# A change to a kernel

A Trainium2 kernel in raw Bass. Each change is traced through the code before it is run; then its result is given, and at the end why.

## The inputs

From the reference program:

~~~python
D_MODEL = 1024
BATCH = 1
SEQ = 256
DEPTH = 2
CHUNK = 64
N_META = 16
NORM_EPS = 1e-6
HEAD_DIM = 64
MIX_WIDTH = D_MODEL
ATTN_HEADS = MIX_WIDTH // 2 // HEAD_DIM
KV_HEADS = ATTN_HEADS // 4
Q_PER_KV = ATTN_HEADS // KV_HEADS
ATTN_Q = ATTN_HEADS * HEAD_DIM
ATTN_KV = KV_HEADS * HEAD_DIM
ATTN_COLS = ATTN_Q + 2 * ATTN_KV
WINDOW = 128
WINDOW_CHUNKS = WINDOW // CHUNK
RWKV_HEADS = MIX_WIDTH // 4 // HEAD_DIM
RWKV_W = RWKV_HEADS * HEAD_DIM
W_RANK = 64
A_RANK = 64
G_RANK = 128
RWKV_COLS = 3 * RWKV_W + W_RANK + A_RANK + G_RANK
GN_EPS = 64e-5
CONV_CH = MIX_WIDTH - ATTN_Q - RWKV_W
CONV_K = 31
CONV_COLS = 2 * CONV_CH
IN_COLS = ATTN_COLS + RWKV_COLS + CONV_COLS
PEER_HEADS = 8
N_KEYS = 128
N_EXPERTS = N_KEYS * N_KEYS
PEER_TOPK = 16
PEER_QDIM = 256
PEER_HALF = PEER_QDIM // 2
PEER_BLOCK = 256
kernel_name = "hymba_rwkv7_conformer_swa_peer_trunk"
_drawn_inputs = setup_inputs
def setup_inputs(seed: int = 0) -> dict:
    key = jax.random.key(seed)
    ks = iter(jax.random.split(key, 40))
    nrm = lambda shape, scale: jax.random.normal(next(ks), shape, jnp.float32) * scale
    return {
        "x": nrm((BATCH, SEQ, D_MODEL), 1.0),
        "meta": nrm((N_META, D_MODEL), 1.0),
        "norm1_g": 1.0 + nrm((DEPTH, D_MODEL), 0.02),
        "w_in": nrm((DEPTH, D_MODEL, IN_COLS), D_MODEL ** -0.5),
        "q_norm_g": 1.0 + nrm((DEPTH, HEAD_DIM), 0.02),
        "k_norm_g": 1.0 + nrm((DEPTH, HEAD_DIM), 0.02),
        "attn_sinks": nrm((DEPTH, ATTN_HEADS), 0.5),
        "rwkv_mu": 0.5 + nrm((DEPTH, RWKV_COLS), 0.2),
        "rwkv_w0": -1.0 + nrm((DEPTH, RWKV_W), 0.5),
        "rwkv_w_lora": nrm((DEPTH, W_RANK, RWKV_W), 0.1),
        "rwkv_a0": nrm((DEPTH, RWKV_W), 0.1),
        "rwkv_a_lora": nrm((DEPTH, A_RANK, RWKV_W), 0.5 * A_RANK ** -0.5),
        "rwkv_g_lora": nrm((DEPTH, G_RANK, RWKV_W), G_RANK ** -0.5),
        "rwkv_k_k": 0.85 + nrm((DEPTH, RWKV_W), 0.05),
        "rwkv_k_a": 1.0 + nrm((DEPTH, RWKV_W), 0.05),
        "rwkv_r_k": nrm((DEPTH, RWKV_HEADS, HEAD_DIM), 0.1),
        "rwkv_gn_g": 1.0 + nrm((DEPTH, RWKV_W), 0.02),
        "rwkv_gn_b": nrm((DEPTH, RWKV_W), 0.02),
        "conv_w": nrm((DEPTH, CONV_K, CONV_CH), CONV_K ** -0.5),
        "conv_b": nrm((DEPTH, CONV_CH), 0.02),
        "conv_ln_g": 1.0 + nrm((DEPTH, CONV_CH), 0.02),
        "conv_ln_b": nrm((DEPTH, CONV_CH), 0.02),
        "w_out": nrm((DEPTH, MIX_WIDTH, D_MODEL), 0.5 * MIX_WIDTH ** -0.5),
        "norm2_g": 1.0 + nrm((DEPTH, D_MODEL), 0.02),
        "peer_wq": nrm((DEPTH, D_MODEL, PEER_HEADS * PEER_QDIM), D_MODEL ** -0.5),
        "peer_keys": nrm((DEPTH, PEER_HEADS, 2, N_KEYS, PEER_HALF), PEER_HALF ** -0.5),
        "peer_u": nrm((DEPTH, N_EXPERTS, D_MODEL), D_MODEL ** -0.5),
        "peer_v": nrm((DEPTH, N_EXPERTS, D_MODEL), PEER_HEADS ** -0.5),
    }
def setup_inputs(seed=0):
    import zlib
    import numpy as np
    out = dict(_drawn_inputs(seed))
    spreads = {}
    factors = {'q_norm_g': 3.131,
     'k_norm_g': 3.554,
     'rwkv_k_k': 21.988,
     'rwkv_gn_b': 2.805,
     'conv_ln_b': 2.776,
     'attn_sinks': 64.0}
    for name, (base, spread) in spreads.items():
        noise = np.random.default_rng([zlib.crc32(name.encode()), seed]).standard_normal(out[name].shape)
        drawn = base * np.exp(spread * noise) if base else spread * noise
        out[name] = __import__('jax').numpy.asarray(drawn.astype(out[name].dtype))
    for name, factor in factors.items():
        out[name] = (out[name] * factor).astype(out[name].dtype)
    return out
~~~

## The kernel

This version passes the check below. Parts that the changes do not touch are left out, as marked.

~~~python
from contextlib import ExitStack
import numpy as np
import concourse.bass as bass
from concourse import mybir
ALU = mybir.AluOpType
ACT = mybir.ActivationFunctionType
AX = mybir.AxisListType
F32 = mybir.dt.float32
F32R = mybir.dt.float32r
U32 = mybir.dt.uint32
P = 128
D = 1024
DC = D // P
SEQ = 256
NMETA = 16
T = SEQ + NMETA
DEPTH = 2
HD = 64
NORM_EPS = 1e-6
GN_EPS = 64e-5
CHUNK = 64
ZR, ZCU, ZCG, ZQ, ZK, ZV = 0, 8, 10, 12, 16, 17
NZ = 18
NR = 8
RWKV = (6, 7, 2, 3, 4, 5, 0, 1)
LORA_AT, KK_AT, RK_AT = 5, 8, 13
NOUT = D // P
NCH = -(-T // CHUNK)
PAD = NCH * CHUNK - T
TP = NCH * CHUNK
LEVELS = (1, 2, 4, 8, 16, 32)
CONV_K = 31
CPAD = CONV_K - 1
AH = 8
PH = 8
NKEYS = 128
TOPK = 16
NQ = PH * 2
TILES = ((0, NMETA), (NMETA, P), (NMETA + P, P))
NT = len(TILES)
NEG = -3.0e38
FAR = 1.0e30
VEC = dict(norm1=(0, 8), norm2=(8, 8), qg=(16, 1), kg=(17, 1), mu=(18, 8), w0=(26, 2), a0=(28, 2), k_k=(30, 2),
           k_a=(32, 2), r_k=(34, 2), gn_g=(36, 2), gn_b=(38, 2), conv_b=(40, 2), ln_g=(42, 2), ln_b=(44, 2),
           conv_w=(46, 2 * CONV_K), sink=(46 + 2 * CONV_K, AH))
NVEC = 46 + 2 * CONV_K + AH
RES = dict(ident=(0, P), ones=(P, P), iota=(2 * P, P), norm_eps=(3 * P, 1), gn_eps=(3 * P + 1, 1), fold=(3 * P + 2, 32))
NRES = 3 * P + 34
MIX = {}
NMIX = 0
for _name, _n in (("blk", P), ("mask4", 4 * CHUNK), ("id2", CHUNK), ("negm1", CHUNK), ("negm1T", CHUNK),
                  ("mT", (len(LEVELS) - 1) * CHUNK), ("keep", TP), ("distM", NMETA), ("distA", 144), ("distB", 208)):
    MIX[_name] = (NMIX, _n)
    NMIX += _n
NL = 6
NH = 4
UN = 12
AHEAD = 3
NPROJ = NZ + NOUT + NQ
NU0 = NPROJ
NV0 = NU0 + NKEYS
NW = NV0 + NKEYS
NP = NV0 + AHEAD
NLV = NW - NP
OHT = 4
UB = 4
PEEL = 2 * UB
NEXP = NKEYS * NKEYS
NG = 32
TG = T - NG
REP = P // NG
SLOTS = PH * TOPK // REP
ROWS = 5
TAIL = 2
ARENA = P * (T - NG) + 2 * D
DOT_AT = [3 + 7 * m // 4 for m in range(SLOTS)]
SUM_AT = [64 + 7 * m // 4 for m in range(SLOTS)]
GELU_AT = 60
class Layer:
    def __init__(self, l):
        self.last = l == DEPTH - 1
        self.t0 = NMETA if self.last else 0
        self.nt = T - self.t0
        self.nd = self.nt - NG
        self.steps = self.nd // OHT
        self.split = NKEYS - self.steps
        self.quiet = self.split - 4
        self.tiles = [x for x in TILES if x[0] >= self.t0]
        assert self.split % UB == 0 and self.steps % UB == 0
def times(eng, n0, n1, body):
    whole = (n1 - n0) // UN
    if whole:
        with eng.Fori(0, whole) as it:
            for n in range(n0, n0 + UN):
                body(n, it)
    for n in range(n0 + whole * UN, n1):
        body(n, 0)
LAYERS = [Layer(l) for l in range(DEPTH)]
G0 = [sum(LAYERS[m].steps for m in range(l)) for l in range(DEPTH + 1)]
HM0 = [sum(LAYERS[m].steps - 1 for m in range(l)) for l in range(DEPTH + 1)]
GATE_BANKS = (0, 5)
HALF = D // 2
BLOCKS = ((0, 0), (1, 0), (0, 1), (1, 1))
EQ_BANK, IOTA_BANK = 6, 7
PACK = 4
PACKED = TILES[0]
SCN = [[1 if x == PACKED else 4 for x in L.tiles] for L in LAYERS]
SC0 = [sum(sum(SCN[m]) for m in range(l)) for l in range(DEPTH)]
A0 = [sum(2 * len(LAYERS[m].tiles) for m in range(l)) for l in range(DEPTH + 1)]
KEYS_OF = (NMETA, 144, 208)
V_TILES = (("z", 0, P, (0, 0)), ("z", P, 16, (0, 1)), ("vcat", 0, P, (1, 0)), ("vcat", P, 80, (1, 1)))
Q2_AT = [(1, 0, 0, T), (2, 0, 0, T), (7, 0, 0, T), (0, 0, 0, T), (1, T, 0, 512 - T), (2, T, 512 - T, 2 * T - 512)]
WU, WU_DVE = ((0, 2, 3), (2, 2, 4), (4, 1, 7)), 4
YB = ((0, 4, 6), (4, 1, 4))
HALVES = (slice(0, HD), slice(HD, P))
WARM = dict(first=36, norm=14)
SQ_DVE = 6
PE_STEPS = 7
REQUESTS = 6
SLOPES = [2.0 ** (-8.0 * (h + 1) / AH) for h in range(AH)]
# ... lines 121 to 129 left out
    def put(name, a):
        a = np.asarray(a, np.float32)
        mix[:a.shape[0], MIX[name][0]:MIX[name][0] + MIX[name][1]] = a.reshape(a.shape[0], -1)
# ... lines 133 to 135 left out
    both = lambda a: np.concatenate([a, a], 0)
# ... lines 137 to 144 left out
    def dist(q0, keys):
        q = q0 + np.arange(P)[:, None]
        k = np.asarray(keys)[None]
        qc, kc = (q - NMETA) // CHUNK, (k - NMETA) // CHUNK
        ok = (k < NMETA) | ((kc <= qc) & (kc >= qc - 1))
        return np.where(ok, np.abs(q - k), FAR)
# ... lines 151 to 154 left out
    def __init__(self, eng, sem):
        self.eng, self.sem, self.n = eng, sem, 0
    def __call__(self, ins):
        ins.then_inc(self.sem, 1)
        self.n = self.n + 1
        self.eng.wait_ge(self.sem, self.n)
class Arena:
    def __init__(self, tensor, start=0):
        self.t, self.at = tensor, start
    def take(self, n, parts=P):
        a = self.t[0:parts, self.at:self.at + n]
        self.at += n
        assert self.at <= self.t.shape[1], self.at
        return a
def splits(n):
    return [(a, min(P, n - a)) for a in range(0, n, P)]
def bc(ap, axis, n):
    a = ap.unsqueeze(axis)
    shape = list(a.shape)
    shape[axis] = n
    return a.broadcast_to(shape)
def trunk(nc, h0, vec, res_c, mix_c, lora_c, keys_c, w_c, u_c, v_c, ur_c, out):
    with ExitStack() as ctx:
        def sb(name, cols, dt=F32, parts=P):
            return ctx.enter_context(nc.sbuf_tensor(name, [parts, cols], dt))
        def twice(raw, low, cols):
            with nc.sbuf_tensor(raw, [P, cols], F32) as a:
                pass
            return a, sb(low, cols, F32R)
        def sem(name):
            return ctx.enter_context(nc.semaphore(name))
# ... lines 186 to 195 left out
        zero_t = sb("zeros", P + 2)
        arena_t = sb("arena", ARENA)
        ps = ctx.enter_context(nc.psum_tensor("ps", [P, 8, 512], F32))
# ... lines 199 to 210 left out
        def act_pair(L, i):
            return act_both[:, i % UB, 0:L.nd], act_both[:, i % UB, L.nd:2 * L.nd]
# ... lines 213 to 220 left out
        def res(name):
            a, n = RES[name]
            return res_t[:, a:a + n]
        ident, ones, iota, fold = res("ident"), res("ones"), res("iota"), res("fold")
        def vcol(l, name, i=0, parts=slice(0, P)):
            a = VEC[name][0] + i
            return vecs[parts, l, a:a + 1]
        A = Arena(arena_t)
# ... lines 229 to 236 left out
        def two(n=T):
            return A.take(2 * n).rearrange("p (j t) -> p j t", j=2)
# ... lines 239 to 268 left out
        ti, tt_, xm = (a.rearrange("p j (c t) -> p j c t", c=NCH) for a in (be, ka, t3))
# ... lines 270 to 274 left out
        Z = Arena(z_t)
# ... lines 276 to 285 left out
        C = Arena(pq_t)
# ... lines 287 to 300 left out
        def mix(name, parts=P):
            a, n = MIX[name]
            return mix_m[0:parts, a:a + n]
# ... lines 304 to 310 left out
        s_zero = sem("zeros_set")
# ... lines 312 to 343 left out
        s_ti = sem("inverse_ready")
# ... lines 345 to 347 left out
        s_up = sem("update_in_psum")
# ... lines 349 to 403 left out
        def after(steps):
            next(steps, None)
        def groups(l):
            for i, (s, q) in enumerate((s, q) for s in range(NT) if TILES[s] in LAYERS[l].tiles for q in range(2)):
                yield A0[l] + i, s, q, KEYS_OF[s], kcat if s == 2 else qn[:, 4, :]
        def high_of(l, n):
            at = (l * NW + n) % NH * D
            return whi_t[:, at:at + D]
        def low_of(l, n, t):
            at = (l * NW + n) % NL * D
            return t[:, at:at + D]
# ... lines 415 to 423 left out
            def load(l, n, src, it=0):
                slot = (l * NW + n) % NL
                if l or n >= NL:
                    sp.wait_ge(s_use, l * NW + n - NL + 1 + UN * it)
                sp.dma_start(wraw_t[:, slot * D:(slot + 1) * D], src).then_inc(s_w[slot], 16)
# ... lines 429 to 439 left out
                sp.wait_ge(s_xn, (2 * l + 2) * DC)
                sp.dma_start(keys.rearrange("p m n -> p (m n)"), keys_c[l]).then_inc(s_keys, 16)
                for first, src in ((NU0, u_c), (NV0, v_c)):
                    times(sp, first, first + NKEYS, lambda n, it: load(l, n, src[l, UN * it + n - first], it))
            for b, (tt, hh) in enumerate(BLOCKS):
                sp.wait_ge(s_don[b % 2], b // 2 + 1)
                sp.dma_start(out[tt * P:(tt + 1) * P, hh * HALF:(hh + 1) * HALF],
                             done_t[:, b * HALF:(b + 1) * HALF]).then_inc(s_out, 16)
            sp.wait_ge(s_out, 16 * len(BLOCKS))
        @block.gpsimd
        def _(pool):
            nc.gpsimd.memset(zero_t[:, :], 0.0).then_inc(s_zero, 1)
            g = nc.gpsimd
            link = Link(pool, s_gl)
            def low(l, n, it=0):
                pool.wait_ge(s_hi, l * NW + n + 1 + UN * it)
                g.tensor_tensor(low_of(l, n, wlo_t), low_of(l, n, wraw_t), high_of(l, n).bitcast(F32),
                                ALU.subtract).then_inc(s_lo, 1)
            def lows(l, n0, n1):
                times(pool, n0, n1, lambda n, it: low(l, n, it))
            for l in range(DEPTH):
                lows(l, 0 if l == 0 else AHEAD, NZ + AHEAD)
                pool.wait_ge(s_ea, l * (NZ + NQ) + ZQ)
                link(g.memset(cu[:, :, 0:CPAD], 0.0))
                link(g.tensor_tensor(cu[:, :, CPAD:CPAD + T], z[:, ZCU:ZCU + 2, 1:T + 1], cacc[:, :, :], ALU.mult))
                for k in range(CONV_K):
                    for j in range(2):
                        dst = cacc if k == 0 else ctmp
                        ins = g.tensor_scalar(dst[:, j, :], cu[:, j, k:k + T], vcol(l, "conv_w", j * CONV_K + k),
                                              vcol(l, "conv_b", j) if k == 0 else None, ALU.mult,
                                              *((ALU.add,) if k == 0 else ()))
                        if j == 0:
                            ins.then_inc(s_gl, 1)
                            link.n += 1
                        else:
                            link(ins)
                    if k:
                        ins = g.tensor_tensor(cacc[:, :, :], cacc[:, :, :], ctmp[:, :, :], ALU.add)
                        link(ins) if k < CONV_K - 1 else ins.then_inc(s_conv, 1)
                lows(l, NZ + AHEAD, NP)
                pool.wait_ge(s_ix, l + 1)
                pool.wait_ge(s_use, l * NW + NV0)
                pool.wait_ge(s_gm, G0[l + 1])
                for k in range(2 * SLOTS):
                    n = 2 * SLOTS * l + k
                    if n >= ROWS:
                        pool.wait_ge(s_rf, n - ROWS + 1)
                    g.indirect_dma_start(
                        rows[n % ROWS], None, tables[k // SLOTS],
                        bass.IndirectOffsetOnAxis(g_idx[:, k % SLOTS:k % SLOTS + 1], 0)).then_inc(s_row[n % ROWS], 16)
                if l < DEPTH - 1:
                    for n in range(AHEAD):
                        low(l + 1, n)
        @block.scalar
        def _(act):
            link = Link(act, s_al)
            req = [0]
            done = [0]
            def asked():
                req[0] += 1
                act.wait_ge(s_ar, req[0])
            def root(a, pieces=None, scale=1.0, eps=0.0):
                for dst, src in pieces or ((a, a),):
                    ins = nc.scalar.activation(dst, src, ACT.Sqrt, scale=scale, bias=eps)
                return ins
            def rsqrt(a, pieces=None, scale=1.0, eps=0.0):
                for dst, src in pieces or ((a, a),):
                    ins = nc.scalar.activation(dst, src, ACT.Ln, scale=scale, bias=eps)
                link(ins)
                return nc.scalar.activation(a, a, ACT.Exp, scale=-0.5)
            def norm_scale(l, k):
                act.wait_ge(s_ss, 2 * l + k + 1)
                root(var, ((var, ps[:, 0, 0:T]),), 1.0 / D, res("norm_eps")).then_inc(s_rs, 1)
            def high(l, n, it=0):
                if n >= NW:
                    l, n = l + 1, n - NW
                if l == DEPTH:
                    return
                act.wait_ge(s_w[(l * NW + n) % NL], 16 * (UN // NL) * it + 16 * ((l * NW + n) // NL + 1))
                if l or n >= NH:
                    act.wait_ge(s_use, l * NW + n - NH + 1 + UN * it)
                nc.scalar.copy(high_of(l, n), low_of(l, n, wraw_t)).then_inc(s_hi, 1)
            def x_high(l, k, src, t0=0, chunks=range(DC)):
                for c in chunks:
                    if k != 1:
                        act.wait_ge(s_xn, (2 * l + k // 2) * DC + c + 1)
                    nc.scalar.copy(xh[:, c, t0:T], src[:, c, t0:T]).then_inc(s_xh, 1)
            def square(l, k, c):
                act.wait_ge(s_ed, l * NOUT + c + 1) if k else act.wait_ge(s_hd, DC * (l - 1) + c + 1)
                nc.scalar.activation(sq[:, c, :], h[:, c, :], ACT.Square).then_inc(s_sq, 1)
            def squares(l):
                if l:
                    for c in range(DC):
                        square(l, 0, c)
                else:
                    for half in range(2):
                        w = slice(half * DC // 2, (half + 1) * DC // 2)
                        act.wait_ge(s_h0[half], 16)
                        nc.scalar.activation(sq[:, w, :], h[:, w, :], ACT.Square).then_inc(s_sq, DC // 2)
            def evacuate(l, n, dst, nt):
                high(l, n + AHEAD)
                act.wait_ge(s_use, l * NW + n + 1)
                nc.scalar.copy(dst, ps[:, 1 + n % 2, 0:nt]).then_inc(s_ea, 1)
            def evacuate_stay(l, n):
                c = RWKV[n]
                high(l, n + AHEAD)
                if n == 0:
                    act.wait_ge(s_om, l + 1)
                act.wait_ge(s_use, l * NW + n + 1)
                nc.scalar.activation(zs[:, c, :], ps[:, 1 + n % 2, 0:T], ACT.Identity,
                                     scale=stay[:, c:c + 1]).then_inc(s_ea, 1)
# ... lines 551 to 589 left out
            for l in range(DEPTH):
                L = LAYERS[l]
# ... lines 592 to 606 left out
                for j in range(2):
                    nc.scalar.activation(ea[:, j, :], ps[:, 3 + j, 0:T], ACT.Sigmoid,
                                         bias=vcol(l, "w0", j)).then_inc(s_ag, 1)
                for j in range(2):
                    nc.scalar.activation(aa[:, j, :], ps[:, 5 + j, 0:T], ACT.Sigmoid,
                                         bias=vcol(l, "a0", j)).then_inc(s_ag, 1)
                for j in range(2):
                    nc.scalar.copy(gg[:, j, :], ps[:, 7 if j == 0 else 0, 0:T]).then_inc(s_ag, 1)
                act.wait_ge(s_zs, NR * l + 4)
                for j in range(2):
                    nc.scalar.activation(t2[:, j, :], zs[:, 2 + j, :], ACT.Square,
                                         scale=vcol(l, "k_k", j)).then_inc(s_k2, 1)
                for n in range(LORA_AT, NR):
                    evacuate_stay(l, n)
# ... lines 621 to 647 left out
                for b in range(len(LEVELS) - 1):
                    for j in range(2):
                        act.wait_ge(s_x, 2 * (len(LEVELS) - 1) * l + 2 * b + j + 1)
                        src = ps[:, 3 + j, 0:NCH * CHUNK].rearrange("p (c t) -> p c t", c=NCH)
                        nc.scalar.copy(xm[:, j], src).then_inc(s_xc, 1)
                    for _ in range(5):
                        after(steps)
# ... lines 655 to 703 left out
                def gelu(i, it):
                    high(l, NU0 + i + AHEAD, it)
                    act.wait_ge(s_use, l * NW + NU0 + i + 1 + UN * it)
                    nc.scalar.activation(hid[l][:, bass.ds(UN * it + i, 1), :].squeeze(1),
                                         ps[:, 1 + i % UB, 0:L.nd], ACT.Gelu_apprx_tanh).then_inc(s_gelu, 1)
# ... lines 709 to 724 left out
                def act_high(i, it=0):
                    act.wait_ge(s_use, l * NW + NV0 + i - UB + 1 + UN * it)
                    nc.scalar.copy(act_pair(L, i)[0],
                                   hid[l][:, bass.ds(UN * it + i, 1), :].squeeze(1)).then_inc(s_ah, 1)
                def highs(i, it):
                    high(l, NV0 + i + AHEAD, it)
                    act_high(i + AHEAD, it)
                act.wait_ge(s_gm, G0[l + 1])
                for i in range(AHEAD):
                    act_high(i)
                times(act, 0, GELU_AT, highs)
                act.wait_ge(s_rf, 2 * SLOTS * l + SLOTS)
                nc.scalar.activation(g_dot, g_dot, ACT.Gelu_apprx_tanh).then_inc(s_gg, 1)
                times(act, GELU_AT, NKEYS - AHEAD, highs)
                for i in range(AHEAD):
                    high(l, NW + i)
                if L.last:
                    for b in (0, 2):
                        act.wait_ge(s_ot, b // 2 + 1)
                        nc.scalar.copy(done_t[:, b * HALF:(b + 1) * HALF], ps[:, b, :]).then_inc(s_don[0], 1)
        @block.tensor
        def _(pe):
            def mm(out_, lhsT, rhs, start, stop):
                return nc.tensor.matmul(out_, lhsT, rhs, start=start, stop=stop, skip_group_check=True)
            req = [0]
            def asked():
                req[0] += 1
                pe.wait_ge(s_pe, req[0])
            def warm(n, bank):
                for _ in range(n):
                    mm(ps[:, bank, 0:P], zero_t[:, 0:P], zero_t[:, 0:P], True, True)
            def square_sums(l, k):
                if k:
                    pe.wait_ge(s_qa, (SQ_DVE - 1) * (l + 1))
                for c in (0, *range(SQ_DVE, DC)) if k else range(DC):
                    pe.wait_ge(s_sq, (2 * l + k) * DC + c + 1)
                    last = mm(ps[:, 0, 0:T], ones, sq[:, c, :], c == 0, c == DC - 1)
                last.then_inc(s_ss, 1)
            def tile(l, n, out_of, hi_of, lo_of, it=0, ready=None):
                a, b = whi[:, (l * NW + n) % NH], wlo[:, (l * NW + n) % NL]
                pe.wait_ge(s_lo, l * NP + n + 1 + UN * it)
                for c in range(DC):
                    if ready:
                        ready(c)
                    mm(out_of(c), a[:, c, :], hi_of(c), c == 0, False)
                    mm(out_of(c), a[:, c, :], lo_of(c), False, False)
                    last = mm(out_of(c), b[:, c, :], hi_of(c), False, c == DC - 1)
                last.then_inc(s_use, 1)
            def project(l, n, t0=0, it=0, bank=None, nt=None, ready=None):
                t1_ = T if nt is None else t0 + nt
                o = ps[:, 1 + n % 2 if bank is None else bank, 0:t1_ - t0]
                tile(l, n, lambda c: o, lambda c: xh[:, c, t0:t1_], lambda c: xl[:, c, t0:t1_], it, ready)
            def attention(l):
                pe.wait_ge(s_q2, l + 1)
                pe.wait_ge(s_ea, l * (NZ + NQ) + NZ)
                for c, (bank, at, t0, n) in enumerate(Q2_AT):
                    last = mm(ps[:, bank, at:at + n], blk, sq[:, min(c, 4), t0:t0 + n], True, True)
                last.then_inc(s_q2s, 1)
                yield
# ... lines 784 to 792 left out
                def scores(n, s, q, nk, kt):
                    r = slice(q * HD, (q + 1) * HD)
                    q0, nq = TILES[s]
                    for c in range(4):
                        last = mm(ps[0:nq, 1 + c // 2, (c % 2) * nk:(c % 2 + 1) * nk], qn[r, c, q0:q0 + nq],
                                  kt[r, 0:nk], True, True)
                    last.then_inc(s_ts, 1)
# ... lines 800 to 827 left out
            def x_split(l, k):
                return lambda c: pe.wait_ge(s_xl, (3 * l + k) * DC + c + 1)
            for l in range(DEPTH):
# ... lines 831 to 836 left out
                L = LAYERS[l]
                def proj_in(n):
                    if n >= 2:
                        pe.wait_ge(s_ea, l * (NZ + NQ) + n - 1)
                        if n < NR + 2:
                            pe.wait_ge(s_zs, NR * l + n - 1)
                    project(l, n, ready=None if n else x_split(l, 0))
                for n in range(NZ):
                    if n == LORA_AT:
# ... lines 846 to 848 left out
                        for j in range(2):
                            mm(ps[:, 3 + j, 0:T], lora[0:HD, 0, j * P:(j + 1) * P], th[0:HD, :],
                               True, True).then_inc(s_lora, 1)
                        for j in range(2):
                            mm(ps[:, 5 + j, 0:T], lora[HD:P, 0, j * P:(j + 1) * P], zs[HD:P, 6, :],
                               True, True).then_inc(s_lora, 1)
                        for j in range(2):
                            mm(ps[:, 7 if j == 0 else 0, 0:T], lora[:, 1, j * P:(j + 1) * P], sg[:, :],
                               True, True).then_inc(s_lora, 1)
                    if n == KK_AT:
                        pe.wait_ge(s_ag, 6 * l + 6)
# ... lines 860 to 884 left out
                for c in range(NCH):
# ... lines 886 to 888 left out
                    for j in range(2):
                        for m, a in enumerate((ka, be)):
                            for r in HALVES:
                                mm(ps[r, 5 + c % 2, (j * 4 + 2 * m) * CHUNK:(j * 4 + 2 * m + 2) * CHUNK],
                                   a[r, j, w], alrh[r, :, j, w], True, True)
                        for r in HALVES:
                            last = mm(ps[r, 3 + j, c * CHUNK:(c + 1) * CHUNK], al[r, j, w], be[r, j, w], True, True)
                    last.then_inc(s_gram, 1)
                    if c >= 3:
                        after(steps)
                def product(bank, a, b_, j):
                    for c in range(NCH):
                        for r in HALVES:
                            last = mm(ps[r, bank, c * CHUNK:(c + 1) * CHUNK], a[r, j, c, :], b_[r, j, c, :], True, True)
                    return last
                def quads(out_, a, b_, start=False):
                    for j in range(2):
                        for r in HALVES:
                            last = mm(out_(r, j), a(r, j), b_(r, j), start and j == 0, True)
                    return last
                part = lambda bank, c: lambda r, j: ps[r, bank, (2 * c + j) * HD:(2 * c + j + 1) * HD]
                pe.wait_ge(s_qs, l + 1)
                pe.wait_ge(s_grc, NCH * (l + 1))
                for c in range(NCH):
                    last = quads(part(0 if c < 4 else 7, c % 4), lambda r, j: gram[r, c, j, 0, :],
                                 lambda r, j: vtok[r, c, j, :], c % 4 == 0)
                last.then_inc(s_x0, 1)
                nlev = len(LEVELS) - 1
                for b in range(nlev):
                    for j in range(2):
                        pe.wait_ge(s_ti, 2 * nlev * l + 2 * b + j + 1)
                        product(3 + j, cm, ti, j).then_inc(s_x, 1)
                    after(steps)
                    for j in range(2):
                        pe.wait_ge(s_xc, 2 * nlev * l + 2 * b + j + 1)
                        pe.wait_ge(s_tt, 2 * (nlev + 1) * l + 2 * b + j + 1)
                        if b < nlev - 1:
                            product(5 + j, tt_, xm, j).then_inc(s_up, 1)
                        after(steps)
                        if b == 0:
                            pe.wait_ge(s_x0c, 2 * (l + 1))
                        product(7 - 7 * j, xm, tt_, j).then_inc(s_up, 1)
                        after(steps)
                for c in range(NCH - 1):
                    quads(part(5, c), lambda r, j: ktok[r, c, j, :], lambda r, j: vtok[r, c, j, :], c == 0)
                for k, (c0, cn, bank) in enumerate(WU):
                    for j in range(2):
                        pe.wait_ge(s_tt, 2 * (nlev + 1) * l + 2 * nlev + j + 1)
                        for c in range(c0, c0 + cn):
                            for r in HALVES:
                                at = (2 * (c - c0) + j) * P
                                last = mm(ps[r, bank, at:at + P].rearrange("p (m n) -> p m n", m=2), tt_[r, j, c, :],
                                          vkb[r, c, 3:5, j, :], True, True)
                    last.then_inc(s_wu, 1)
                for c in range(NCH - 1):
                    quads(part(6, c), lambda r, j: vtok[r, c, j, :], lambda r, j: gram[r, c, j, 1, :], c == 0)
                after(steps)
                def solved(c):
                    for k, (c0, cn, bank) in enumerate(WU):
                        if c0 == c:
                            if bank == WU_DVE:
                                pe.wait_ge(s_wud, l + 1)
                            else:
                                pe.wait_ge(s_wua, (len(WU) - 1) * l + len([x for x in WU[:k + 1] if x[2] != WU_DVE]))
# ... lines 953 to 1006 left out
                for m in range(NOUT):
# ... lines 1008 to 1010 left out
                    else:
                        pe.wait_ge(s_ea, l * (NZ + NQ) + NZ)
                    project(l, n, L.t0, ready=None if m else x_split(l, 1))
                square_sums(l, 1)
                warm(WARM["norm"], 3)
                for m in range(NQ):
                    n = NZ + NOUT + m
                    if m >= 2:
                        pe.wait_ge(s_ea, l * (NZ + NQ) + NZ + m - 1)
                    project(l, n, L.t0, ready=None if m else x_split(l, 2))
                pe.wait_ge(s_xd, l + 1)
# ... lines 1022 to 1025 left out
                pe.wait_ge(s_keys, 16 * (l + 1))
                pe.wait_ge(s_ea, (l + 1) * (NZ + NQ))
                for s, (t0, nt) in enumerate(L.tiles):
                    for g in range(SCN[l][s]):
# ... lines 1030 to 1041 left out
                def hidden(i, it=0):
                    if i >= UB and i - UB <= L.split:
                        pe.wait_ge(s_gelu, l * NKEYS + i - UB + 1 + UN * it)
                    elif i >= UB:
                        pe.wait_ge(s_hm, HM0[l] + i - UB - L.split + UN * it)
                    project(l, NU0 + i, L.t0, it, 1 + i % UB, L.nd)
                def spread(k, it=0):
                    pe.wait_ge(s_oh, G0[l] + k + 1 + UN * it)
                    if k >= 2:
                        pe.wait_ge(s_gm, G0[l] + k - 1 + UN * it)
                    for t in range(OHT):
                        last = mm(ps[:, GATE_BANKS[k % 2], t * P:(t + 1) * P], ohB[:, k % 2, t, :],
                                  ohA[:, k % 2, t, :], True, True)
                    last.then_inc(s_gp, 1)
# ... lines 1056 to 1079 left out
                def hidden_spread(k, it):
                    hidden(L.split + k, it)
                    spread(k, it)
                times(pe, PEEL, L.steps, hidden_spread)
                def output_ready(i, it=0):
                    pe.wait_ge(s_act, l * NKEYS + i + 1 + UN * it)
                    n = NV0 + i
                    if n < NP:
                        pe.wait_ge(s_lo, l * NP + n + 1)
                    else:
                        pe.wait_ge(s_lv, l * NLV + n - NP + 1 + UN * it)
                def chunk(i, c):
                    g = l * NW + NV0 + i
                    mm(ps[:, c, 0:2 * L.nd], whi[:, g % NH, c, :], act_both[:, i % UB, 0:2 * L.nd], i == 0, True)
                    return mm(ps[:, c, 0:L.nd], wlo[:, g % NL, c, :], act_pair(L, i)[0], False, True)
                def output(i, it=0):
                    output_ready(i, it)
                    for c in range(DC):
                        last = chunk(i, c)
                    last.then_inc(s_use, 1)
# ... lines 1100 to 1123 left out
        def _(dve):
# ... lines 1125 to 1127 left out
            def ask_pe(ins):
                ins.then_inc(s_pe, 1)
                npe[0] += 1
            def ask_pe_and_wait(ins):
                ask_pe(ins)
                dve.wait_ge(s_pe, npe[0])
            def pe_done():
                npd[0] += 1
                dve.wait_ge(s_pd, npd[0])
            def act_done(n=1):
                nad[0] += n
                dve.wait_ge(s_ad, nad[0])
            nrs = [0]
            def scaled(a):
                nrs[0] += 1
                dve.wait_ge(s_rs, nrs[0])
                link(v.reciprocal(a, a))
            def x_low(l, k, src, dst, t0, c):
                dve.wait_ge(s_xh, (3 * l + k) * DC + c + 1)
                v.tensor_tensor(dst[:, c, t0:T], src[:, c, t0:T], xh[:, c, t0:T].bitcast(F32),
                                ALU.subtract).then_inc(s_xl, 1)
            def norm(l, k, t0=0):
                scaled(var)
                for c in range(DC):
                    v.scalar_tensor_tensor(xn[:, c, t0:T], h[:, c, t0:T], vcol(l, "norm2" if k else "norm1", c),
                                           var[:, t0:T], ALU.mult, ALU.mult).then_inc(s_xn, 1)
                    if c:
                        x_low(l, 2 * k, xn, xl, t0, c - 1)
                x_low(l, 2 * k, xn, xl, t0, DC - 1)
            def add_square(l, c):
                dve.wait_ge(s_sq, (2 * l + 1) * DC + c + 1)
                if c > 1:
                    dve.wait_ge(s_qa, (SQ_DVE - 1) * l + c - 1)
                v.tensor_tensor(sq[:, 0, :], sq[:, 0, :], sq[:, c, :], ALU.add).then_inc(s_qa, 1)
            def cms(j, b):
                return v.tensor_tensor(cm[:, j], gram[:, :, j, 2, :], bc(mT[:, b], 1, NCH), ALU.mult)
            def update(bank):
                return ps[:, bank, 0:NCH * CHUNK].rearrange("p (c t) -> p c t", c=NCH)
            def attention(l):
                L = LAYERS[l]
# ... lines 1168 to 1188 left out
                for n, s, q, nk, _ in groups(l):
# ... lines 1190 to 1212 left out
                    link(v.tensor_scalar(nm, m_, -1.0, None, ALU.mult))
                    v.tensor_tensor(es, sink, m_, ALU.subtract).then_inc(s_te, 1)
                    yield
                    yield
# ... lines 1217 to 1221 left out
            for l in range(DEPTH):
# ... lines 1223 to 1227 left out
                L = LAYERS[l]
                at = VEC["mu"][0]
                v.tensor_scalar(stay, vecs[:, l, at:at + NR], -1.0, 1.0, ALU.mult, ALU.add).then_inc(s_om, 1)
                norm(l, 0)
                dve.wait_ge(s_mix, 32 * (l + 1))
                def shift(n):
                    c = RWKV[n]
                    dve.wait_ge(s_ea, l * (NZ + NQ) + n + 1)
                    v.scalar_tensor_tensor(zs[:, c, 1:T], ps[:, 1 + n % 2, 0:T - 1], vcol(l, "mu", c), zs[:, c, 1:T],
                                           ALU.mult, ALU.add).then_inc(s_zs, 1)
                for n in range(6):
                    shift(n)
# ... lines 1240 to 1245 left out
                for j in range(2):
                    link(v.tensor_tensor_scan(cum[:, j, :], keep, lw[:, j, :], 0.0, ALU.mult, ALU.add))
                v.tensor_tensor(lw[:, :, :], cum[:, :, :], lw[:, :, :], ALU.subtract).then_inc(s_ar, 1)
                pe_done()
                for j in range(2):
# ... lines 1251 to 1277 left out
                ask_pe(v.tensor_tensor(rh[:, :, w], dall[:, :, w], r_, ALU.mult))
                dve.wait_ge(s_ea, l * (NZ + NQ) + NZ)
                v.tensor_tensor(sq[:, 0:5, :], z[:, ZQ:ZQ + 5, 1:T + 1], z[:, ZQ:ZQ + 5, 1:T + 1],
                                ALU.mult).then_inc(s_q2, 1)
# ... lines 1282 to 1290 left out
                        after(steps)
                dve.wait_ge(s_grc, NCH * (l + 1))
                for j in range(2):
                    link(v.tensor_tensor(ti[:, j], ps[:, 3 + j, 0:NCH * CHUNK].rearrange("p (c t) -> p c t", c=NCH),
                                         bc(negm1, 1, NCH), ALU.mult))
                    link(v.tensor_tensor(ti[:, j], ti[:, j], bc(id2, 1, NCH), ALU.add))
                    cms(j, 0).then_inc(s_ti, 1)
                    link(v.tensor_tensor(tt_[:, j], gram[:, :, j, 2, :], bc(negm1T, 1, NCH), ALU.mult))
                    v.tensor_tensor(tt_[:, j], tt_[:, j], bc(id2, 1, NCH), ALU.add).then_inc(s_tt, 1)
                for b in range(nlev):
                    last = b == nlev - 1
                    for j in range(2):
                        if not last:
                            dve.wait_ge(s_x, 2 * nlev * l + 2 * b + j + 1)
                            link(cms(j, b + 1))
                    after(steps)
                    for j in range(2):
                        up = (2 * (2 * nlev - 1) * l + 4 * b + 2 * j) if not last else \
                            (2 * (2 * nlev - 1) * l + 4 * b + j - 1)
                        if not last:
                            dve.wait_ge(s_up, up + 1)
                            v.tensor_tensor(ti[:, j], ti[:, j], update(5 + j), ALU.subtract).then_inc(s_ti, 1)
                        after(steps)
                        dve.wait_ge(s_up, up + 2)
                        v.tensor_tensor(tt_[:, j], tt_[:, j], update(7 - 7 * j), ALU.subtract).then_inc(s_tt, 1)
                        after(steps)
                k, (c0, cn, bank) = [(k, x) for k, x in enumerate(WU) if x[2] == WU_DVE][0]
                dve.wait_ge(s_wu, len(WU) * l + k + 1)
                v.tensor_scalar(wu[:, c0:c0 + cn].rearrange("p c j m n -> p (c j m n)"), ps[:, bank, 0:2 * P * cn], -1.0,
                                None, ALU.mult).then_inc(s_wud, 1)
                after(steps)
                def carry(c):
                    dve.wait_ge(s_n, (NCH - 1) * l + c + 1)
                    v.tensor_tensor(state[:, c], ps[:, 5, c * P:(c + 1) * P].rearrange("p (j n) -> p j n", j=2),
                                    bc(dall[:, :, (c + 1) * CHUNK - 1], 2, HD), ALU.mult).then_inc(s_st, 1)
                carry(0)
                dve.wait_ge(s_g, l + 1)
                n = NCH - 2
                v.tensor_tensor(step[:, 1:NCH - 1].rearrange("p c j n -> p (c j) n"),
                                ps[:, 0, P:P * (NCH - 1)].rearrange("p (x n) -> p x n", n=HD), bc(id2, 1, 2 * n),
                                ALU.add).then_inc(s_gc, 1)
                after(steps)
                dve.wait_ge(s_r, l + 1)
                v.tensor_tensor(rh[:, :, CHUNK:TP].rearrange("p j (c t) -> p j c t", c=NCH - 1),
                                ps[:, 3, :].rearrange("p (c j t) -> p j c t", c=NCH - 1, j=2),
                                rh[:, :, CHUNK:TP].rearrange("p j (c t) -> p j c t", c=NCH - 1),
                                ALU.add).then_inc(s_rc, 1)
                for c in range(1, NCH - 1):
                    carry(c)
# ... lines 1340 to 1374 left out
                for m in range(NOUT):
                    dve.wait_ge(s_use, l * NW + NZ + m + 1)
                    v.tensor_tensor(h[:, m, L.t0:T], h[:, m, L.t0:T], ps[:, 1 + (NZ + m) % 2, 0:L.nt],
                                    ALU.add).then_inc(s_ed, 1)
                    if 2 <= m <= SQ_DVE:
                        add_square(l, m - 1)
# ... lines 1381 to 1383 left out
                v.tensor_tensor(xs_rep.rearrange("p (c q t) -> p c q t", c=DC, q=REP),
                                bc(xh[:, :, TG:T].bitcast(F32), 2, REP), bc(xl[:, :, TG:T].bitcast(F32), 2, REP),
                                ALU.add).then_inc(s_xd, 1)
                for s in range(len(L.tiles)):
                    dve.wait_ge(s_sc, SC0[l] + sum(SCN[l][:s + 1]))
# ... lines 1389 to 1392 left out
                    def top16(items, val, idx, src):
                        def each(f):
                            for it_ in items[:-1]:
                                f(*it_).then_inc(s_dl, 1)
                                link.n += 1
                            link(f(*items[-1]))
                        each(lambda *a: v.max(val(*a)[:, 0:8], src(*a)))
                        each(lambda *a: v.max_index(idx(*a)[:, 0:8], val(*a)[:, 0:8], src(*a)))
                        each(lambda *a: v.match_replace(src(*a), val(*a)[:, 0:8], src(*a), NEG))
                        each(lambda *a: v.max(val(*a)[:, 8:16], src(*a)))
                        each(lambda *a: v.max_index(idx(*a)[:, 8:16], val(*a)[:, 8:16], src(*a)))
# ... lines 1404 to 1438 left out
                if l:
                    link(v.tensor_scalar(g_dot, g_dot, float(l * NEXP), None, ALU.add))
                v.scalar_tensor_tensor(g_idx, g_at, float(NKEYS), g_dot, ALU.mult, ALU.add).then_inc(s_ix, 1)
                for s, (t0, nt) in enumerate(L.tiles):
                    nt = min(nt, L.t0 + L.nd - t0)
# ... lines 1444 to 1447 left out
                def matches(k):
                    g = L.t0 + OHT * k
                    if k >= 2:
                        dve.wait_ge(s_gp, G0[l] + k - 1)
                    v.tensor_tensor(ohB[:, k % 2], iota_ps, bc(sel[:, 2, g:g + OHT], 2, P),
                                    ALU.is_equal).then_inc(s_dl, 1)
                    if k:
                        dve.wait_ge(s_oh, G0[l] + k)
                    v.tensor_tensor(eq, iota_ps, bc(sel[:, 1, g:g + OHT], 2, P), ALU.is_equal).then_inc(s_dl, 1)
                    link.n += 2
                def gates(k):
                    g = L.t0 + OHT * k
                    dve.wait_ge(s_dl, link.n)
                    v.tensor_tensor(ohA[:, k % 2], eq, bc(sel[:, 0, g:g + OHT], 2, P), ALU.mult).then_inc(s_oh, 1)
                def tile_gates(k):
                    dve.wait_ge(s_gelu, l * NKEYS + L.split + k + 1)
                    if k:
                        dve.wait_ge(s_gm, G0[l] + k)
                        row = hid[l][:, L.split + k, 0:OHT * k]
                        v.tensor_tensor(row, row, ps[:, 1 + (L.split + k) % UB, 0:OHT * k],
                                        ALU.mult).then_inc(s_hm, 1)
                def apply(k):
                    n = L.split + k + 1
                    w = slice(OHT * k, OHT * (k + 1))
                    gate = ps[:, GATE_BANKS[k % 2], :].rearrange("p (t i) -> p i t", t=OHT)
                    dve.wait_ge(s_gp, G0[l] + k + 1)
                    hv = hid[l][:, 0:n, w]
                    ins = v.tensor_tensor(hv, hv, gate[:, 0:n, :], ALU.mult)
                    if n < NKEYS:
                        ins = v.tensor_copy(hid[l][:, n:NKEYS, w], gate[:, n:NKEYS, :])
                    ins.then_inc(s_gm, 1)
# ... lines 1479 to 1487 left out
                def act_low(i):
                    dve.wait_ge(s_ah, l * NKEYS + i + 1)
                    ah, al_ = act_pair(L, i)
                    v.tensor_tensor(al_, hid[l][:, i, :], ah.bitcast(F32), ALU.subtract).then_inc(s_act, 1)
                def weight_low(i):
                    n = NV0 + i
                    dve.wait_ge(s_hi, l * NW + n + 1)
                    v.tensor_tensor(low_of(l, n, wlo_t), low_of(l, n, wraw_t), high_of(l, n).bitcast(F32),
                                    ALU.subtract).then_inc(s_lv, 1)
                def landed(k):
                    n = 2 * SLOTS * l + k
                    dve.wait_ge(s_row[n % ROWS], 16 * (n // ROWS + 1))
                    return rows[n % ROWS]
                def expert_dot(m):
                    r = landed(m)
                    v.tensor_tensor_reduce(r, r, xs_rep, 1.0, 0.0, ALU.mult, ALU.add,
                                           g_dot[:, m:m + 1]).then_inc(s_rf, 1)
                def expert_sum(m):
                    if m == 0:
                        dve.wait_ge(s_gg, l + 1)
                        link(v.tensor_tensor(g_dot, g_dot, g_gate, ALU.mult))
                    r = landed(SLOTS + m)
                    if m == 0:
                        v.tensor_scalar(g_sum, r, g_dot[:, 0:1], None, ALU.mult).then_inc(s_rf, 1)
                    else:
                        dve.wait_ge(s_rf, 2 * SLOTS * l + SLOTS + m)
                        v.scalar_tensor_tensor(g_sum, r, g_dot[:, m:m + 1], g_sum, ALU.mult, ALU.add).then_inc(s_rf, 1)
                for i in range(AHEAD):
                    act_low(i)
# ... lines 1517 to 1523 left out
                for c in range(DC):
# ... lines 1525 to 1529 left out
                    link(v.tensor_tensor(hc, hc, ps[:, c, 0:L.nd], ALU.add))
                    v.tensor_tensor(ha, ha, ps[:, c, L.nd:2 * L.nd + NG], ALU.add).then_inc(s_hd, 1)
                if L.last:
                    for b in (1, 3):
# ... lines 1534 to 1537 left out
def weight_tiles(w):
    n = w.shape[1] // P
    return w.reshape(DC, P, n, P).transpose(2, 1, 0, 3).reshape(n, P, D)
# ... lines 1541 to 1554 left out
        def put(name, value):
            at, n = VEC[name]
            vec[:, l, at:at + n] = value
# ... lines 1558 to 1577 left out
def kernel(**inputs):
    import concourse.bacc as bacc
    from concourse.bass_utils import run_bass_kernel_spmd
    arrays = {k: np.ascontiguousarray(a) for k, a in lay_out(inputs).items()}
    nc = bacc.Bacc("TRN2", target_bir_lowering=False, num_devices=1)
    aps = {k: nc.dram_tensor(k, a.shape, mybir.dt.from_np(a.dtype), kind="ExternalInput").ap()
           for k, a in arrays.items()}
    out = nc.dram_tensor("out", (SEQ, D), F32, kind="ExternalOutput").ap()
    trunk(nc, out=out, **aps)
    got = run_bass_kernel_spmd(nc, [arrays], core_ids=[0]).results[0]["out"]
    return got.reshape(1, SEQ, D)
~~~

## The check

Each version is built for the chip and then run in the instruction-level simulator with its race detector on. The run must end, and the outputs must be finite and agree with the reference within bounds. A version can fail by a data race, a semaphore race, a deadlock, NaN or inf, wrong values, a read of memory that it has not written, or a refusal by the build. The simulator fills memory that was never written with NaN and refuses most reads of bytes that still belong to an earlier tile.

## Change 1, to the kernel above

~~~diff
--- before.py
+++ after.py
@@ -31,6 +31,8 @@
 LEVELS = (1, 2, 4, 8, 16, 32)
 CONV_K = 31
 CPAD = CONV_K - 1
+IDLE = 2
+UP_BANKS, FILL_BANK = (5, 4), 6
 AH = 8
 PH = 8
 NKEYS = 128
@@ -458,7 +460,7 @@
             def lows(l, n0, n1):
                 times(pool, n0, n1, lambda n, it: low(l, n, it))
             for l in range(DEPTH):
-                lows(l, 0 if l == 0 else AHEAD, NZ + AHEAD)
+                lows(l, 0 if l == 0 else AHEAD, NZ)
                 pool.wait_ge(s_ea, l * (NZ + NQ) + ZQ)
                 link(g.memset(cu[:, :, 0:CPAD], 0.0))
                 link(g.tensor_tensor(cu[:, :, CPAD:CPAD + T], z[:, ZCU:ZCU + 2, 1:T + 1], cacc[:, :, :], ALU.mult))
@@ -466,8 +468,7 @@
                     for j in range(2):
                         dst = cacc if k == 0 else ctmp
                         ins = g.tensor_scalar(dst[:, j, :], cu[:, j, k:k + T], vcol(l, "conv_w", j * CONV_K + k),
-                                              vcol(l, "conv_b", j) if k == 0 else None, ALU.mult,
-                                              *((ALU.add,) if k == 0 else ()))
+                                              vcol(l, "conv_b", j) if k == 0 else 0.0, ALU.mult, ALU.add)
                         if j == 0:
                             ins.then_inc(s_gl, 1)
                             link.n += 1
@@ -476,7 +477,7 @@
                     if k:
                         ins = g.tensor_tensor(cacc[:, :, :], cacc[:, :, :], ctmp[:, :, :], ALU.add)
                         link(ins) if k < CONV_K - 1 else ins.then_inc(s_conv, 1)
-                lows(l, NZ + AHEAD, NP)
+                lows(l, NZ, NP)
                 pool.wait_ge(s_ix, l + 1)
                 pool.wait_ge(s_use, l * NW + NV0)
                 pool.wait_ge(s_gm, G0[l + 1])
@@ -753,6 +754,9 @@
             def warm(n, bank):
                 for _ in range(n):
                     mm(ps[:, bank, 0:P], zero_t[:, 0:P], zero_t[:, 0:P], True, True)
+            def fill(n):
+                for _ in range(n):
+                    mm(ps[:, FILL_BANK, NCH * CHUNK:NCH * CHUNK + P], zero_t[:, 0:P], zero_t[:, 0:P], False, True)
             def square_sums(l, k):
                 if k:
                     pe.wait_ge(s_qa, (SQ_DVE - 1) * (l + 1))
@@ -916,14 +920,16 @@
                 nlev = len(LEVELS) - 1
                 for b in range(nlev):
                     for j in range(2):
+                        fill(IDLE)
                         pe.wait_ge(s_ti, 2 * nlev * l + 2 * b + j + 1)
                         product(3 + j, cm, ti, j).then_inc(s_x, 1)
                     after(steps)
                     for j in range(2):
+                        fill(2 * IDLE)
                         pe.wait_ge(s_xc, 2 * nlev * l + 2 * b + j + 1)
                         pe.wait_ge(s_tt, 2 * (nlev + 1) * l + 2 * b + j + 1)
                         if b < nlev - 1:
-                            product(5 + j, tt_, xm, j).then_inc(s_up, 1)
+                            product(UP_BANKS[j], tt_, xm, j).then_inc(s_up, 1)
                         after(steps)
                         if b == 0:
                             pe.wait_ge(s_x0c, 2 * (l + 1))
@@ -1309,7 +1315,7 @@
                             (2 * (2 * nlev - 1) * l + 4 * b + j - 1)
                         if not last:
                             dve.wait_ge(s_up, up + 1)
-                            v.tensor_tensor(ti[:, j], ti[:, j], update(5 + j), ALU.subtract).then_inc(s_ti, 1)
+                            v.tensor_tensor(ti[:, j], ti[:, j], update(UP_BANKS[j]), ALU.subtract).then_inc(s_ti, 1)
                         after(steps)
                         dve.wait_ge(s_up, up + 2)
                         v.tensor_tensor(tt_[:, j], tt_[:, j], update(7 - 7 * j), ALU.subtract).then_inc(s_tt, 1)
~~~

### Trace

1. The hunks in order.
 - Constants: `IDLE = 2`, `UP_BANKS, FILL_BANK = (5, 4), 6`.
 - Pool: the first `lows` ends at NZ = 18 instead of 21. The second starts at 18 instead of 21. Both touch wlo slots and `s_lo`.
 - Pool conv `tensor_scalar`: for k > 0 the second op becomes `+ 0.0`. It writes `ctmp`.
 - PE: a new `fill(n)` writes bank 6, columns 320:448, from `zero_t`, with start False.
 - PE level loop: `fill(2)` before each `s_ti` wait and `fill(4)` before each `s_xc` wait. The update product for j=1 moves from bank 6 to bank 4.
 - DVE: `update(UP_BANKS[j])` follows it.

2. Pool counts. For l=0 the lows run n = 0..17, then conv, then 18..NP-1. For l=1 they run 3..17, then 18..NP-1, with 0..2 made at the end of layer 0. Each n is still produced once and in order, so the PE wait `s_lo >= l*NP + n + 1` names the same tile as before.

3. Can the later low(18..20) close a cycle? Conv waits for `s_ea >= l*34 + 12`. Those twelve evacuations need PE tiles 0..11, which need lows 0..11, all issued earlier on Pool. Tiles 12..17 need lows 12..17, also before conv. PE tile 18 is the first that needs a low issued after conv. It is the first out-projection tile, and nothing in the printed conv waits on it. The attention and RWKV phases on PE use no `s_lo`. No cycle is found.

4. Are the weight slots still safe with low(18) late? low(18) reads wraw slot 18%6 = 0 and whi slot 18%4 = 2. Load 24 into wraw slot 0 waits `s_use >= 24-6+1 = 19`. high(22) into whi slot 2 waits `s_use >= 22-4+1 = 19`. Use 19 is posted by PE tile 18, which waits for low(18). For low(20), load 26 and high(24) both wait for use 21, which needs low(20). The wlo slot written by low(18) last held tile 12. Low(18) waits `s_hi >= 19`, and high(18) waited for use 15, so that slot is free. Act's high(18..20) need at most use 17, so Act is not held.

5. Does conv start too early? Before, low(20) needed `s_hi >= 21`, posted by Act in evacuate(17). Now low(17) needs `s_hi >= 18`, and the explicit wait for twelve evacuations follows. Conv reads z tiles 8 and 9 and `cacc`, which holds the gate from tiles 10 and 11. Those are evacuations 8..11, covered by a count of 12. Later evacuations write z tiles 12..17, which conv does not read. The places of `cu` and `ctmp` are in lines left out, so an overlap with a buffer still live at evacuations 14..16 cannot be excluded. Nothing printed shows one.

6. The conv instruction: scalar1 is a [P,1] SBUF column and scalar2 the immediate 0.0, with mult then add. The k = 0 form already used two ops with an AP as the second. All operands are in SBUF, as GpSimd needs. Adding 0.0 leaves values alone. The j = 0 increment and `link.n` bookkeeping are unchanged.

7. Bank 4, level b=0. `product(4, cm, ti, 1)` waits `s_ti >= 2`. The DVE read of ps[:,4] for the first `ti[:,1]` precedes `cms(1,0)`, which posts it, and that read was itself linked. Act waits `s_x >= 2`, copies bank 4 into `xm[:,1]` and posts `s_xc` = 2. PE for j=1 waits `s_xc >= 2` and `s_tt >= 2`, then writes the update into bank 4. The Act read is therefore over before the overwrite.

8. The DVE read of that update: j=1, b=0 has up = 2, so it waits `s_up >= 3`. PE posts are j=0: 1 (bank 5), 2 (bank 7); j=1: 3 (bank 4), 4 (bank 0). The count matches. DVE then posts `s_ti` = 4.

9. Next overwrite of bank 4, b=1: `product(4, ...)` waits `s_ti >= 2+1+1 = 4`, so the DVE read is done. In the middle, b=3: x waits 8, the update needs `s_xc >= 8`, and DVE posts `s_ti` = 10. Last, b=4: x waits 10, and no update is made because `b < nlev - 1` is false. Layer 1 adds 10 to the `s_ti` and `s_xc` thresholds, and each layer posts exactly 10 of each.

10. Bank 4 after the loop: WU's entry (2,2,4) writes it. PE has already waited for `s_xc` = 10 at b=4, j=1, so the last Act copy is finished. DVE's last bank 4 update read is covered by `s_ti` = 10. Bank 4 has no other reader in this phase.

11. Bank 6 and its readers. Is anything still reading when the first fill lands? Gram chunks c = 1 and 3 were placed in bank 5 + c%2 = 6, and their copies count in `s_grc`. PE executes `pe.wait_ge(s_grc, NCH * (l + 1))` before the level loop. DVE no longer reads bank 6 in the loop, and Act reads 3 and 4 there. Attention scores use banks 1 and 2. Its other PE lines are partly left out, but the original wrote whole updates into bank 6 during b = 0..3, so a conflicting use would have to be at b=4 only. That remains unseen.

12. Fill columns: NCH*CHUNK = 320, end 448, within 512. The output is fp32 [128,128], operands are fp32 in SBUF. `zero_t` has 130 columns and its memset is what `warm` also uses. The `s_zero` wait on PE is not printed.

13. Fill accumulates, so can it read unwritten PSUM or NaN? Gram chunks fill columns 0..511: (j*4+2m)*64 gives starts 0, 128, 256, 384 of width 128, on both halves. The last start=True write to bank 6 is c=3, j=1, m=1 at 384:512, which leaves bits clear elsewhere. So 320:384 is overwritten with zero, and 384:448 gets zero added to finite gram data. Both are written memory.

14. Do set bits spoil the later `quads(part(6, c), ...)`, which spans columns 0..511? For c=0, j=0 both halves use start=True, and each half clears the bits of the whole 2 KiB bank for its two quadrants. The Trainium skill's PSUM page gives that zero region on trn2. The remaining quads, at 320:448 for c = 2 and 3 included, find clear bits and overwrite. Their data holds no fill residue. PE matmuls complete in program order, so no fill lands after the clear.

15. Bank 5 still carries the j=0 update. `quads(part(5, c))` after the loop follows DVE's last read at b=3, covered by `s_ti` >= 9. The fill matmuls post no semaphore, so no count on `s_x` or `s_up` shifts.

16. Weighing. The riskiest new access is the update into bank 4, where x was just placed; it is closed by `pe.wait_ge(s_xc, 2 * nlev * l + 2 * b + j + 1)` before the write and the `s_ti` wait before the next x. The fill in bank 6 is closed by the `s_grc` wait and the start=True at c=0. What remains is the unseen placing of conv buffers and attention lines. The forecast is a pass.

Verdict before the run: it passes the check (chance of passing: 88 in 100).

### Result

The version passed the check. It also gave the right result on a Trainium2 chip.

## Why change 1 passed

A near version failed with a data race:

~~~text
PsumBankConflict: PSUM bank conflict (core 0): DVE READ(ps) and the earlier PE WRITE(ps) both use PSUM bank 6, partitions 0-31, and nothing orders them: the earlier instruction is PE instruction #752 and engine DVE is only synchronized with PE instructions through #728.
Prior Instruction I-5803 :  PE Matmult out=[dt.float32@ps_set+3392:[[4096, 128], [1, 128]]] in=[dt.float32@zeros_set:[[130, 128], [1, 128]], dt.float32@zeros_set:[[130, 128], [1, 128]]] start_tensor_calc=False stop_tensor_calc=True tile_size=(128, 128) tile_position=(0, 0) 
[cut]
~~~

From that version to this one:

~~~diff
--- before.py
+++ after.py
@@ -33,4 +33,5 @@
 CPAD = CONV_K - 1
 IDLE = 2
+UP_BANKS, FILL_BANK = (5, 4), 6
 AH = 8
 PH = 8
@@ -756,5 +757,5 @@
             def fill(n):
                 for _ in range(n):
-                    mm(ps[:, 6, NCH * CHUNK:NCH * CHUNK + P], zero_t[:, 0:P], zero_t[:, 0:P], False, True)
+                    mm(ps[:, FILL_BANK, NCH * CHUNK:NCH * CHUNK + P], zero_t[:, 0:P], zero_t[:, 0:P], False, True)
             def square_sums(l, k):
                 if k:
@@ -929,5 +930,5 @@
                         pe.wait_ge(s_tt, 2 * (nlev + 1) * l + 2 * b + j + 1)
                         if b < nlev - 1:
-                            product(5 + j, tt_, xm, j).then_inc(s_up, 1)
+                            product(UP_BANKS[j], tt_, xm, j).then_inc(s_up, 1)
                         after(steps)
                         if b == 0:
@@ -1315,5 +1316,5 @@
                         if not last:
                             dve.wait_ge(s_up, up + 1)
-                            v.tensor_tensor(ti[:, j], ti[:, j], update(5 + j), ALU.subtract).then_inc(s_ti, 1)
+                            v.tensor_tensor(ti[:, j], ti[:, j], update(UP_BANKS[j]), ALU.subtract).then_inc(s_ti, 1)
                         after(steps)
                         dve.wait_ge(s_up, up + 2)
~~~

The easiest break is `fill`. `fill(IDLE)` runs before `pe.wait_ge(s_ti, ...)`, the wait that covers DVE's read of the previous level's update, so that wait does not hold it behind that read. `fill(2 * IDLE)` runs after both `s_ti` waits of its level, so it is ordered behind that read.

In the near version, `product(5 + j, ...)` put the j=1 update in bank 6. DVE read it with `update(5 + j)`, while the fills wrote the same bank. The message names a PE matmult at offset 3392 = 6*512 + 320, reading `zeros_set`: a fill. It names a DVE READ in bank 6, partitions 0-31, synchronized with PE only through #728, while the fill is #752. The reading line is cut from the message, but the repair moved only the j=1 update out of bank 6 and left the fills there, so the read is `update(6)`. That update covers columns 0:320 and the fill 320:448. Disjoint columns do not help: the message's rule is per bank and 32 partitions, and the Trainium skill's PSUM page says the same.

`UP_BANKS, FILL_BANK = (5, 4), 6` moves the update to bank 4, so no printed DVE read in the level loop touches bank 6. Bank 4 also holds x for j=1. Act's copy of x is finished by the `s_xc` wait before the update overwrites it, and DVE's read by the `s_ti` wait before the next x. Fill bits are cleared by the start=True quads at c=0 in bank 6.

The trace in hindsight. The forecast was right. Steps 7 to 9 and 11 decided it: bank 4 is handed over through `s_xc` and `s_ti`, and DVE leaves bank 6. Their counts recompute correctly.

Step 10 is false in "Bank 4 has no other reader in this phase": after the loop DVE reads the WU result in bank 4 through `ps[:, bank, 0:2 * P * cn]`, behind `s_wu`.

Step 11's "would have to be at b=4 only" rested on left-out attention lines and is not established. Its `s_grc` closure also rests on unprinted copies, and step 3's "use no `s_lo`" on partly printed phases. Step 5 left the placing of `cu` and `ctmp` open. The pass settles these for the simulated run, and the separate chip run gave the right result.

To carry over. When filler matmuls are added ahead of a wait, check that no other engine can still be reading their PSUM bank, whatever the columns. If a result is moved to free that bank, recheck the hand-over in the bank it moves to.
